# Starting the up-projection weight sums during the retention heads, with a shared mLSTM/weight-sum buffer, staged buffer hand-over and reordered PSUM pools

A Trainium2 kernel in Tile, reviewed for correctness before it was run.

## The reference

~~~python
import jax, jax.numpy as jnp
from jax import lax
import numpy as np
D_MODEL = 1024
BATCH = 1
SEQ = 1024
DEPTH = 1
DEC_BATCH = 8
DEC_SEQ = 8
PAST_LEN = 8192
PAGE_SIZE = 128
HEAD_DIM = 128
N_RET_HEADS = 4
N_ML_HEADS = 4
RET_W = N_RET_HEADS * HEAD_DIM
ML_W = N_ML_HEADS * HEAD_DIM
MIX_W = RET_W + ML_W
IN_COLS = 4 * RET_W + 4 * ML_W + 2 * N_ML_HEADS
D_FF = 2816
CONV_W = 3
CHUNK = 128
ROPE_BASE = 10000.0
EPS = 1e-6
M_INIT = -1e30
kernel_name = "retnet_mlstm_parallel_heads_convffn_step"
def rmsnorm(x, g):
    xf = x.astype(jnp.float32)
    y = xf * lax.rsqrt(jnp.mean(xf * xf, axis=-1, keepdims=True) + EPS)
    return (y * g.astype(jnp.float32)).astype(x.dtype)
def head_groupnorm(h, g):
    mu = jnp.mean(h, axis=-1, keepdims=True)
    var = jnp.mean(jnp.square(h - mu), axis=-1, keepdims=True)
    y = (h - mu) * lax.rsqrt(var + EPS)
    B, L, H, D = h.shape
    return y.reshape(B, L, H * D) * g.astype(jnp.float32)
def rotary(x, pos):
    D = x.shape[-1]
    freqs = ROPE_BASE ** (-jnp.arange(0, D, 2, dtype=jnp.float32) / D)
    ang = pos.astype(jnp.float32)[:, None] * freqs[None, :]
    cos = jnp.cos(ang)[None, :, None, :]
    sin = jnp.sin(ang)[None, :, None, :]
    x1, x2 = x[..., : D // 2], x[..., D // 2:]
    return jnp.concatenate([x1 * cos - x2 * sin, x1 * sin + x2 * cos], axis=-1)
def to_chunks(x, c):
    B, L, H = x.shape[:3]
    x = x.reshape((B, L // c, c, H) + x.shape[3:])
    return jnp.swapaxes(jnp.moveaxis(x, 1, 0), 2, 3)
def from_chunks(x):
    nc, B, H, c, D = x.shape
    x = jnp.moveaxis(jnp.swapaxes(x, 2, 3), 0, 1)
    return x.reshape(B, nc * c, H, D)
def retention_chunked(q, k, v, S0):
    L = q.shape[1]
    H = q.shape[2]
    c = min(CHUNK, L)
    lg = jnp.log(1.0 - 2.0 ** (-5.0 - jnp.arange(H, dtype=jnp.float32)))
    idx = jnp.arange(c)
    causal = idx[:, None] >= idx[None, :]
    expo = (idx[:, None] - idx[None, :]).astype(jnp.float32)[None] * lg[:, None, None]
    dmat = jnp.where(causal[None], jnp.exp(jnp.where(causal[None], expo, 0.0)), 0.0)
    xi = jnp.exp((idx + 1).astype(jnp.float32)[None, :] * lg[:, None])
    zeta = jnp.exp((c - 1 - idx).astype(jnp.float32)[None, :] * lg[:, None])
    chunk_decay = jnp.exp(c * lg)
    def step(S, inp):
        qc, kc, vc = inp
        scores = jnp.einsum('bhnd,bhmd->bhnm', qc, kc) * dmat[None]
        out = (jnp.einsum('bhnm,bhmv->bhnv', scores, vc)
               + jnp.einsum('bhnd,bhdv->bhnv', qc, S) * xi[None, :, :, None])
        S_new = (S * chunk_decay[None, :, None, None]
                 + jnp.einsum('bhmd,bhmv->bhdv', kc * zeta[None, :, :, None], vc))
        return S_new, out
    S_fin, outs = lax.scan(step, S0, (to_chunks(q, c), to_chunks(k, c), to_chunks(v, c)))
    return from_chunks(outs), S_fin
def mlstm_chunked(q, k, v, ig, fg, C0, n0, m0):
    L = q.shape[1]
    c = min(CHUNK, L)
    logf = jax.nn.log_sigmoid(fg)
    idx = jnp.arange(c)
    causal = idx[:, None] >= idx[None, :]
    ig_c = jnp.moveaxis(ig.reshape(ig.shape[0], L // c, c, ig.shape[2]), 1, 0).swapaxes(2, 3)
    lf_c = jnp.moveaxis(logf.reshape(logf.shape[0], L // c, c, logf.shape[2]), 1, 0).swapaxes(2, 3)
    def step(carry, inp):
        C, n, m = carry
        qc, kc, vc, ic, lfc = inp
        b = jnp.cumsum(lfc, axis=-1)
        logw = b[..., :, None] - b[..., None, :] + ic[..., None, :]
        logw = jnp.where(causal, logw, -jnp.inf)
        m_t = jnp.maximum(b + m[..., None], jnp.max(logw, axis=-1))
        w = jnp.exp(logw - m_t[..., None])
        inter = jnp.exp(b + m[..., None] - m_t)
        s = jnp.einsum('bhtd,bhsd->bhts', qc, kc) * w
        num = (jnp.einsum('bhts,bhsv->bhtv', s, vc)
               + inter[..., None] * jnp.einsum('bhvd,bhtd->bhtv', C, qc))
        den_dot = jnp.sum(s, axis=-1) + inter * jnp.einsum('bhd,bhtd->bht', n, qc)
        den = jnp.maximum(jnp.abs(den_dot), jnp.exp(-m_t))
        h = num / den[..., None]
        m_new = m_t[..., -1]
        wl = jnp.exp(b[..., -1:] - b + ic - m_new[..., None])
        decay = jnp.exp(b[..., -1] + m - m_new)
        C_new = decay[..., None, None] * C + jnp.einsum('bhsv,bhsd->bhvd', vc * wl[..., None], kc)
        n_new = decay[..., None] * n + jnp.einsum('bhs,bhsd->bhd', wl, kc)
        return (C_new, n_new, m_new), h
    (C_f, n_f, m_f), outs = lax.scan(
        step, (C0, n0, m0),
        (to_chunks(q, c), to_chunks(k, c), to_chunks(v, c), ig_c, lf_c))
    return from_chunks(outs), C_f, n_f, m_f
def decoder_layer(x, pos, S_ret, C, n, m, conv_buf,
                  pre_mix_g, w_in, b_g, ret_g, ml_g, w_out, post_mix_g,
                  pre_ffn_g, w_up, conv_w, conv_b, w_down, post_ffn_g):
    B, L, _ = x.shape
    f32 = jnp.float32
    h = rmsnorm(x, pre_mix_g)
    proj = (h @ w_in).astype(f32)
    o = 0
    def take(width):
        nonlocal o
        seg = proj[..., o:o + width]
        o += width
        return seg
    q_r = take(RET_W).reshape(B, L, N_RET_HEADS, HEAD_DIM)
    k_r = take(RET_W).reshape(B, L, N_RET_HEADS, HEAD_DIM)
    v_r = take(RET_W).reshape(B, L, N_RET_HEADS, HEAD_DIM)
    g_r = take(RET_W)
    q_m = take(ML_W).reshape(B, L, N_ML_HEADS, HEAD_DIM)
    k_m = take(ML_W).reshape(B, L, N_ML_HEADS, HEAD_DIM)
    v_m = take(ML_W).reshape(B, L, N_ML_HEADS, HEAD_DIM)
    o_m = take(ML_W)
    gates = take(2 * N_ML_HEADS) + b_g.astype(f32)
    i_pre, f_pre = gates[..., :N_ML_HEADS], gates[..., N_ML_HEADS:]
    scale = HEAD_DIM ** -0.5
    q_r = rotary(q_r, pos)
    k_r = rotary(k_r, pos) * scale
    ret_out, S_new = retention_chunked(q_r, k_r, v_r, S_ret.astype(f32))
    ret_y = head_groupnorm(ret_out, ret_g) * jax.nn.silu(g_r)
    ml_out, C_new, n_new, m_new = mlstm_chunked(
        q_m, k_m * scale, v_m, i_pre, f_pre,
        C.astype(f32), n.astype(f32), m.astype(f32))
    ml_y = head_groupnorm(ml_out, ml_g) * jax.nn.sigmoid(o_m)
    mix = jnp.concatenate([ret_y, ml_y], axis=-1).astype(x.dtype) @ w_out
    x = x + rmsnorm(mix, post_mix_g)
    h2 = rmsnorm(x, pre_ffn_g)
    up = h2 @ w_up
    padded = jnp.concatenate([conv_buf.astype(up.dtype), up], axis=1)
    conv = sum(padded[:, j:j + L] * conv_w[j] for j in range(CONV_W)) + conv_b
    new_buf = padded[:, L:]
    gate, val = conv[..., :D_FF], conv[..., D_FF:]
    ffn = (jax.nn.gelu(gate.astype(f32), approximate=True) * val.astype(f32)).astype(x.dtype) @ w_down
    x = x + rmsnorm(ffn, post_ffn_g)
    return x, S_new, C_new, n_new, m_new, new_buf
def setup_inputs(seed: int = 0) -> dict:
    key = jax.random.key(seed)
    ks = jax.random.split(key, 24)
    f32 = jnp.float32
    nrm = lambda k, shape, s: jax.random.normal(k, shape, f32) * s
    gain = lambda k, shape: 1.0 + 0.05 * jax.random.normal(k, shape, f32)
    f_bias = jnp.linspace(3.0, 6.0, N_ML_HEADS, dtype=f32)
    b_gates = jnp.concatenate([
        nrm(ks[0], (DEPTH, N_ML_HEADS), 0.01),
        f_bias[None] + nrm(ks[1], (DEPTH, N_ML_HEADS), 0.01)], axis=-1)
    return {
        "x_prompt": nrm(ks[2], (BATCH, SEQ, D_MODEL), 1.0),
        "x_sample": nrm(ks[3], (DEC_BATCH, DEC_SEQ, D_MODEL), 1.0),
        "state_ret": nrm(ks[4], (DEPTH, DEC_BATCH, N_RET_HEADS, HEAD_DIM, HEAD_DIM), 0.1),
        "state_mlstm_C": nrm(ks[5], (DEPTH, DEC_BATCH, N_ML_HEADS, HEAD_DIM, HEAD_DIM), 0.1),
        "state_mlstm_n": nrm(ks[6], (DEPTH, DEC_BATCH, N_ML_HEADS, HEAD_DIM), 0.1),
        "state_mlstm_m": nrm(ks[7], (DEPTH, DEC_BATCH, N_ML_HEADS), 1.0),
        "cache_ffn_conv": nrm(ks[8], (DEPTH, DEC_BATCH, CONV_W - 1, 2 * D_FF), 1.0),
        "pre_mix_gain": gain(ks[9], (DEPTH, D_MODEL)),
        "w_in": nrm(ks[10], (DEPTH, D_MODEL, IN_COLS), D_MODEL ** -0.5),
        "b_gates": b_gates,
        "ret_head_gain": gain(ks[11], (DEPTH, RET_W)),
        "mlstm_head_gain": gain(ks[12], (DEPTH, ML_W)),
        "w_out": nrm(ks[13], (DEPTH, MIX_W, D_MODEL), MIX_W ** -0.5),
        "post_mix_gain": gain(ks[14], (DEPTH, D_MODEL)),
        "pre_ffn_gain": gain(ks[15], (DEPTH, D_MODEL)),
        "w_up": nrm(ks[16], (DEPTH, D_MODEL, 2 * D_FF), D_MODEL ** -0.5),
        "conv_w": nrm(ks[17], (DEPTH, CONV_W, 2 * D_FF), CONV_W ** -0.5),
        "conv_b": nrm(ks[18], (DEPTH, 2 * D_FF), 0.02),
        "w_down": nrm(ks[19], (DEPTH, D_FF, D_MODEL), D_FF ** -0.5),
        "post_ffn_gain": gain(ks[20], (DEPTH, D_MODEL)),
    }
def reference(x_prompt, x_sample, state_ret, state_mlstm_C, state_mlstm_n, state_mlstm_m,
              cache_ffn_conv, pre_mix_gain, w_in, b_gates, ret_head_gain, mlstm_head_gain,
              w_out, post_mix_gain, pre_ffn_gain, w_up, conv_w, conv_b, w_down, post_ffn_gain):
    f32 = jnp.float32
    Bp, Lp, _ = x_prompt.shape
    Ls = x_sample.shape[1]
    pos_p = jnp.arange(Lp, dtype=jnp.int32)
    pos_s = PAST_LEN + jnp.arange(Ls, dtype=jnp.int32)
    yp, ys = x_prompt, x_sample
    out_Sp, out_Ss, out_Cp, out_Cs = [], [], [], []
    out_np, out_ns, out_mp, out_ms, out_bp, out_bs = [], [], [], [], [], []
    for l in range(DEPTH):
        params = (pre_mix_gain[l], w_in[l], b_gates[l], ret_head_gain[l], mlstm_head_gain[l],
                  w_out[l], post_mix_gain[l], pre_ffn_gain[l], w_up[l], conv_w[l], conv_b[l],
                  w_down[l], post_ffn_gain[l])
        S0 = jnp.zeros((Bp, N_RET_HEADS, HEAD_DIM, HEAD_DIM), f32)
        C0 = jnp.zeros((Bp, N_ML_HEADS, HEAD_DIM, HEAD_DIM), f32)
        n0 = jnp.zeros((Bp, N_ML_HEADS, HEAD_DIM), f32)
        m0 = jnp.full((Bp, N_ML_HEADS), M_INIT, f32)
        buf0 = jnp.zeros((Bp, CONV_W - 1, 2 * D_FF), x_prompt.dtype)
        yp, Sp, Cp, np_, mp, bp = decoder_layer(yp, pos_p, S0, C0, n0, m0, buf0, *params)
        ys, Ss, Cs, ns, ms, bs = decoder_layer(ys, pos_s, state_ret[l], state_mlstm_C[l],
                                               state_mlstm_n[l], state_mlstm_m[l],
                                               cache_ffn_conv[l], *params)
        out_Sp.append(Sp); out_Ss.append(Ss)
        out_Cp.append(Cp); out_Cs.append(Cs)
        out_np.append(np_); out_ns.append(ns)
        out_mp.append(mp); out_ms.append(ms)
        out_bp.append(bp); out_bs.append(bs)
    return (yp, ys,
            jnp.stack(out_Sp), jnp.stack(out_Ss),
            jnp.stack(out_Cp), jnp.stack(out_Cs),
            jnp.stack(out_np), jnp.stack(out_ns),
            jnp.stack(out_mp), jnp.stack(out_ms),
            jnp.stack(out_bp), jnp.stack(out_bs))
_drawn_inputs = setup_inputs
def setup_inputs(seed=0):
    import zlib
    import numpy as np
    out = dict(_drawn_inputs(seed))
    spreads = {}
    factors = {'conv_b': 3.383}
    for name, (base, spread) in spreads.items():
        noise = np.random.default_rng([zlib.crc32(name.encode()), seed]).standard_normal(out[name].shape)
        drawn = base * np.exp(spread * noise) if base else spread * noise
        out[name] = __import__('jax').numpy.asarray(drawn.astype(out[name].dtype))
    for name, factor in factors.items():
        out[name] = (out[name] * factor).astype(out[name].dtype)
    return out
~~~

## The kernel before

This version passed the check below.

Parts that the change does not touch are left out, as marked.

~~~python
import math
from contextlib import ExitStack, nullcontext
import numpy as np
import concourse.bass as bass
import concourse.tile as tile
from concourse import mybir
from concourse._compat import with_exitstack
F32 = mybir.dt.float32
F32R = mybir.dt.float32r
BF16 = mybir.dt.bfloat16
AF = mybir.ActivationFunctionType
ALU = mybir.AluOpType
P = 128
D = 1024
KT = D // P
LP = 1024
NB = 8
LS = 8
TS = NB * LS
T = LP + TS
CH = 128
NCH = LP // CH
Q = T // 4
BLK = tuple((Q * i, Q) for i in range(4))
PAST = 8192
NH = 4
DFF = 2816
JT = DFF // P
EPS = 1e-6
NEG = -1e30
SCALE = P ** -0.5
KH = JT // 2
HB = 2 * Q
PLAIN = 2
LG = [math.log1p(-(2.0 ** (-5 - h))) for h in range(NH)]
V_PREMIX, V_POSTMIX, V_PREFFN, V_POSTFFN, V_HEAD = 0, 8, 16, 24, 32
V_CW, V_CB, V_BG = 40, 40 + 132, 40 + 176
V_N = V_BG + 2
C_ID, C_BLK, C_RM, C_RMS = 0, 128, 136, 136 + 512
C_ZE, C_XI, C_XI2 = C_RMS + 256, C_RMS + 264, C_RMS + 300
C_N = C_XI2 + 36
X_NEG, X_NEGS, X_SEL = 0, 128, 192
X_N = 192 + 1024
def _tables():
# ... lines 45 to 72 left out
    pos = np.concatenate([np.arange(LP), np.tile(PAST + np.arange(LS), NB)]).astype(np.float32)
# ... lines 74 to 81 left out
def hybrid_layer_kernel(ctx: ExitStack, tc: tile.TileContext, a: dict, o: dict):
    nc = tc.nc
    PSUM = bass.MemoryType.PSUM
    pool = lambda name, **k: ctx.enter_context(tc.tile_pool(name=name, **k))
# ... lines 86 to 89 left out
    last = {}
    cp = pool("cp", bufs=1)
    bigp = pool("bigp", bufs=1)
    wp = pool("wp", bufs=2)
    dr = pool("dr", bufs=1, space=bass.MemoryType.DRAM)
    def slot(i, name, dt=F32R):
        return (bigp if i < 8 else fp).tile([P, 4, 2 * Q], dt, tag=f"x{i}", bufs=1, name=name)
# ... lines 97 to 100 left out
    def flat(name, i, **k):
        t = bigp.tile([P, KT * Q], F32, tag=f"f{i}", name=f"{name}{i}")
        return t.rearrange("p (k n) -> p k n", **k) if k else t
    def bank(p, cols, name, rows=P, dt=F32):
        t = p.tile([P, 512], dt, tag="bank", name=name)
        return t[:rows, :cols]
    def stage_w(src, name):
        st = wp.tile([P, 2 * HB], F32, tag="wst", name=f"st_{name}")[:, :D]
        nc.sync.dma_start(st, src)
        return st
    def split_w(st, name, p=None, tag="w"):
        p = p or wp
        hi = p.tile([P, D], F32R, tag=tag + "hi", name=f"wh_{name}")
        lo = p.tile([P, D], F32R, tag=tag + "lo", name=f"wl_{name}")
        return split_to(st, hi, lo)
    def split_to(x, hi, lo, eng=nc.vector, after=None):
        act, dve = after or (None, None)
        with tc.issue_after(act.ins) if act else nullcontext():
            nc.scalar.activation(hi, x, AF.Copy)
        with tc.issue_after(dve.ins) if dve and eng is nc.vector else nullcontext():
            eng.tensor_tensor(lo, x, hi.bitcast(F32), ALU.subtract)
        return hi, lo
    def load_w(src, name, p=None, tag="w"):
# ... lines 124 to 132 left out
    def rstd_small(out, v, w, name, shape):
        l = w.tile(shape, F32, tag="rs_l", name=f"l_{name}")
        nc.scalar.activation(l, v, AF.Ln)
        r = w.tile(shape, F32, tag="rs_r", name=f"r_{name}")
        last["exp"] = nc.scalar.activation(r, l, AF.Exp, scale=-0.5)
        t = w.tile(shape, F32, tag="rs_t", name=f"t_{name}")
# ... lines 139 to 141 left out
    vec = cp.tile([P, V_N], F32, name="vec")
    ones = cp.tile([P, P], F32, name="ones")
    nc.gpsimd.memset(ones, 1.0)
    eps = cp.tile([P, 1], F32, name="eps")
    nc.gpsimd.memset(eps, EPS)
    def rstd_block(ssq, out, l, r, name, after=None):
        n = out.shape[1]
        ps = bank(psB, n, f"ssqb_{name}")
        with tc.issue_after(after.ins) if after else nullcontext():
            for i, x in enumerate(ssq if type(ssq) is list else [ssq]):
                nc.tensor.matmul(ps, ones, x, start=i == 0, stop=type(ssq) is not list or i == len(ssq) - 1)
        nc.vector.tensor_scalar(out, ps, 1.0 / D, EPS, ALU.mult, ALU.add)
        nc.scalar.activation(l, ps, AF.Ln, scale=1.0 / D, bias=eps)
# ... lines 155 to 158 left out
    def gain_split(x, gain, ops, b):
        for k in range(KT):
            g = vec[:, gain + k:gain + k + 1]
            hi, lo = (t[:, k % 4, qcols(b)] for t in ops[k // 4])
            nc.scalar.activation(hi, x[:, k, :], AF.Copy, scale=g)
            nc.vector.scalar_tensor_tensor(lo, x[:, k, :], g, hi.bitcast(F32), ALU.mult, ALU.subtract)
    def square_sum(x, acc, sq):
        for k in range(KT):
            o_ = sq[k % 2] if k else acc
            if k:
                nc.gpsimd.tensor_tensor(o_, x[:, k, :], x[:, k, :], ALU.mult)
            else:
                nc.scalar.activation(o_, x[:, k, :], AF.Square)
            if k:
                nc.vector.tensor_tensor(acc, acc, o_, ALU.add)
    def xcols(b):
        o0, n = BLK[b]
        return a["x"][:, KT * o0:KT * (o0 + n)].rearrange("p (k n) -> p k n", k=KT)
    mixctx = ExitStack()
    psA = mixctx.enter_context(tc.tile_pool(name="psA", bufs=2, space=PSUM))
    psB = mixctx.enter_context(tc.tile_pool(name="psB", bufs=6, space=PSUM))
    mpool = lambda name, **k: mixctx.enter_context(tc.tile_pool(name=name, **k))
    mp = mpool("mp", bufs=1)
    cst = mp.tile([P, C_RM], F32, name="cst")
    tab = mp.tile([P, 3 * D], F32, name="tab")
    rc = lambda c, n, rows=P: tab[:rows, 2 * T + c - C_RM:2 * T + c - C_RM + n]
    rb = mp.tile([P, T], F32, name="rb")
    ident = cst[:, C_ID:C_ID + P]
    tokp = mpool("tokp", bufs=5)
    m2 = mpool("m2", bufs=2)
    def tok(name, rows=P, dt=F32):
        return tokp.tile([P, T], dt, tag="tok", name=name)[:rows, :]
    h = []
    xs = [flat("x", b, k=KT) for b in range(4)]
    rot = [tab[:, i * T:(i + 1) * T] for i in range(2)]
    nc.sync.dma_start(vec, a["vec"])
    first = (2 * NH, 2 * NH + 1)
    staged = [stage_w(a["wi"][first[0]], f"in{first[0]}")]
    for b in range(4):
        xb = xs[b]
        for k in range(0, KT, 2):
            nc.sync.dma_start(xb[:, k:k + 2, :], xcols(b)[:, k:k + 2, :])
        if b == 0:
            staged.append(stage_w(a["wi"][first[1]], f"in{first[1]}"))
        if b == 1:
            for i in range(2):
# ... lines 205 to 209 left out
    sums = [m2.tile([P, NB, 129], F32, tag=t, bufs=1, name=f"sums_{t}").rearrange("p s v -> p (s v)") for t in ("vx", "sb")]
    sqs = [m2.tile([P, Q], F32, tag="sw", name=f"sq{i}") for i in range(2)]
    for b in range(4):
        n = BLK[b][1]
        if b % 2 == 0:
            h.append(quadrants("h", b // 2))
        gain_split(xs[b], V_PREMIX, h[b // 2], b)
        nts.append(sums[b // 3][:, b % 3 * Q:(b % 3 + 1) * Q])
        square_sum(xs[b], nts[b], sqs)
    rcol = mp.tile([P, 9], F32, name="rcol")
# ... lines 220 to 224 left out
    def token_norms():
        ps = bank(psB, 9, "rcol")
        for c in range(9):
            m = CH if c < 8 else TS
# ... lines 229 to 231 left out
    idb = mp.tile([P, P], BF16, name="idb")
    negb = mp.tile([P, P], BF16, name="negb")
    vts = [mp.tile([P, 2, 129], F32, name=f"vts{i}") for i in range(3)]
    negsb = mp.tile([P, TS], BF16, name="negsb")
    qx = mp.tile([P, NB * (TS + LS)], F32, name="qx")
    nc.gpsimd.memset(qx, 0.0)
    qown = qx.rearrange("p (s t) -> p s t", s=NB)[:, :, :LS]
    sel = mp.tile([100, 2, NH, P], F32R, name="sel")
    gates = []
    def gate_proj():
        xst = m2.tile([P, X_SEL], F32, tag="vx", bufs=1, name="xst")
        nc.sync.dma_start(xst, a["cx"][:, :X_SEL])
        xsel = m2.tile([P, X_N - X_SEL], F32, tag="sb", bufs=1, name="xsel")
# ... lines 245 to 247 left out
        for t in vts:
            nc.gpsimd.memset(t[:, :, P:P + 1], 1.0)
        nc.vector.tensor_copy(negsb, xst[:, X_NEGS:X_NEGS + TS])
        nc.scalar.activation(sel, xsel[:100, :].rearrange("p (j h c) -> p j h c", j=2, h=NH), AF.Copy)
# ... lines 252 to 255 left out
        w = wp.tile([P, D], F32R, tag="whi", name="w_gates").rearrange("p (k c) -> p k c", k=KT)
        split_to(st[:, :, :64], w[:, :, :64], w[:, :, 64:])
        for b in range(4):
            o0, n = BLK[b]
            ps = bank(psA, n, f"gates{b}")
            for k in range(KT):
                for i, x in enumerate(h[b // 2][k // 4]):
                    nc.tensor.matmul(ps, w[:, k, :], x[:, k % 4, qcols(b)], start=k == i == 0,
                                     stop=k == KT - 1 and i == 1)
            gs = m2.tile([P, Q], F32, tag="sw", name=f"gs{b}")[:64, :n]
            nc.scalar.activation(gs, ps[64:, :], AF.Copy)
# ... lines 267 to 271 left out
    uihl = mp.tile([100, T], F32R, name="uihl")
    cols = mp.tile([P, 9, 3 * NH], F32, name="cols")
    small = mp.tile([NH, 4, 16], F32, name="small")
# ... lines 275 to 277 left out
    def put_rows(j, r):
        p0 = 64 * j
        nc.scalar.activation(uihl[p0:p0 + NH, :], r, AF.Copy)
        nc.vector.tensor_tensor(uihl[p0 + 32:p0 + 32 + NH, :], r, uihl[p0:p0 + NH, :].bitcast(F32), ALU.subtract)
    def gate_rows():
        fg, ig = gates
        stk = yT[2][:68, 0, :]
        nc.gpsimd.memset(stk, 0.0)
        e = stk[0:NH, :]
        nc.scalar.activation(e, fg, AF.Abs)
        nc.scalar.activation(e, e, AF.Exp, scale=-1.0)
        w1 = yT[2][:NH, 1, :]
        nc.vector.tensor_scalar(w1, e, 1.0, None, ALU.add)
        yield
        nc.vector.scalar_tensor_tensor(e, w1, -1.0, e, ALU.add, ALU.subtract)
        yield
        nc.scalar.activation(w1, w1, AF.Ln)
        rw = yT[3][:NH, 1, :]
        nc.scalar.activation(rw, w1, AF.Exp, scale=-1.0)
        nc.vector.tensor_tensor(e, e, rw, ALU.mult)
        yield
        nc.vector.tensor_tensor(w1, w1, e, ALU.subtract)
        yield
        lf = fg
        nc.vector.scalar_tensor_tensor(lf, fg, 0.0, w1, ALU.min, ALU.subtract)
        yield
        rst = e
        nc.gpsimd.memset(rst, 1.0)
        rp, rs_ = chunked(rst)
        nc.gpsimd.memset(rp[:, :, 0:1], 0.0)
        nc.gpsimd.memset(rs_[:, :, 0:1], 0.0)
        bb = w1
        nc.vector.tensor_tensor_scan(bb, rst, lf, 0.0, ALU.mult, ALU.add)
        yield
        nc.vector.memset(mst[:, 0:1], NEG)
        yield
        nc.sync.dma_start(mst[:, 8:16], a["m0"])
        mm = rw
        nc.vector.tensor_tensor_scan(mm[:, :LP], lf[:, :LP], ig[:, :LP], NEG, ALU.add, ALU.max)
        yield
        for s in range(NB):
            sl = slice(LP + s * LS, LP + (s + 1) * LS)
            nc.vector.tensor_tensor_scan(mm[:, sl], lf[:, sl], ig[:, sl], mst[:, 8 + s:9 + s], ALU.add, ALU.max)
        nc.scalar.activation(stk[0:NH, :], mm, AF.Exp, scale=-1.0)
        for (src, i0) in zip(chunked(mm), (0, 8)):
            nc.vector.tensor_copy(mend[:, i0:i0 + 8], src[:, :, src.shape[2] - 1])
        nc.vector.tensor_copy(mst[:, 1:8], mend[:, 0:7])
        yield
        nc.sync.dma_start(o["m"], mend)
        u = mm
        nc.vector.tensor_tensor(u, bb, mm, ALU.subtract)
        yield
        aa = bb
        nc.vector.tensor_tensor(aa, ig, bb, ALU.subtract)
        yield
        nc.scalar.activation(stk[64:64 + NH, :], aa, AF.Copy)
        nc.gpsimd.memset(uihl.bitcast(F32), 0.0)
        put_rows(0, u)
        for (src, i0) in zip(chunked(u), (0, 8)):
            nc.vector.tensor_copy(uend[:, i0:i0 + 8], src[:, :, src.shape[2] - 1])
        for (x, col) in ((u, mst), (aa, uend)):
            for (v, i0) in zip(chunked(x), (0, 8)):
                nc.vector.tensor_tensor(v, v, col[:, i0:i0 + 8].unsqueeze(2).broadcast_to([NH, 8, v.shape[2]]), ALU.add)
        nc.scalar.activation(stk[32:32 + NH, :], aa, AF.Exp)
        nc.scalar.activation(u, u, AF.Exp)
        put_rows(1, u)
        nc.vector.memset(cols, 0.0)
        yield
        for g in range(0, 9, 3):
            ps = bank(psB, 288, f"cols{g}").rearrange("p (i c) -> p i c", i=3)
            for i in range(3):
                c = g + i
                n = CH if c < 8 else TS
                nc.tensor.transpose(ps[:n, i, :68], stk[:, c * CH:c * CH + n], ident[:68, :68])
                nc.vector.tensor_copy(cols[:n, c, :].rearrange("p (j r) -> p j r", j=3),
                                      ps[:n, i, :].rearrange("p (j r) -> p j r", j=3)[:, :, :NH])
    yT = []
    def proj(*jobs, mid=None, done=None, banks=lambda i, b: psA):
        ws = [j[2] if len(j) > 2 else load_w(a["wi"][j[0]], f"in{j[0]}") for j in jobs]
        for b in range(4):
            pss = []
            for i, (w, j) in enumerate(zip(ws, jobs)):
                pss.append(bank(banks(i, b), BLK[b][1], f"in{j[0]}_{b}"))
                dense(pss[-1], w, h, b)
            if mid:
                mid(b)
            for ps, j in zip(pss, jobs):
                j[1](b, ps)
            if done:
                done(b)
    def evac_copy(t):
        def f(b, ps):
# ... lines 370 to 377 left out
    def evac_rot(t, name):
        def f(b, ps):
            o0, n = BLK[b]
            sw = m2.tile([P, Q], F32, tag="sw", name=f"sw_{name}{b}")[:, :n]
# ... lines 382 to 391 left out
    def early_gate(hid):
        def f(b, ps):
            o0, n = BLK[b]
            z = m2.tile([P, Q], F32, tag="sw", name=f"z_{hid}{b}")[:, :n]
            y = yT[hid // 2][:, hid % 2, o0:o0 + n]
            nc.vector.tensor_tensor(z, ps, rb[:, o0:o0 + n], ALU.mult)
            last["sigmoid"] = nc.scalar.activation(y, z, AF.Sigmoid)
            nc.vector.tensor_tensor(y, y, z, ALU.mult)
        return f
    def late_gate(hid):
        z = tok(f"z_{hid}")
        def f(b, ps):
            o0, n = BLK[b]
            zb = z[:, o0:o0 + n]
            y = yT[hid // 2][:, hid % 2, o0:o0 + n]
            nc.vector.tensor_tensor(zb, ps, rb[:, o0:o0 + n], ALU.mult)
            with tc.issue_after(last["exp"].ins):
                last["sigmoid"] = nc.scalar.activation(zb, zb, AF.Sigmoid)
            nc.vector.tensor_tensor(y, y, zb, ALU.mult)
        return f
    EARLY = (0, 1, 2, 3)
    early = []
    def mix_head(hd, ml):
        nm = ("m" if ml else "r") + str(hd)
        hid = hd + (NH if ml else 0)
        W = 129 if ml else P
        if hid == 0:
            vs = [tok(f"v_r{i}") for i in range(2)]
            proj(*((i, evac_copy(t), w) for i, t, w in zip(first, vs, wv)))
            early.extend(vs)
        v = early.pop(0) if early else tok(f"v_{nm}")
        q, k = tok(f"q_{nm}"), tok(f"k_{nm}")
        if ml:
            proj((16 + hd, evac_norm(q, 1.0)))
            proj((20 + hd, evac_norm(k, SCALE)))
            proj((24 + hd, evac_copy(v)))
        else:
            eq, ek = evac_rot(q, f"q{nm}"), evac_rot(k, f"k{nm}")
            if hd == 0:
                proj((0, eq), mid=pre_norm, banks=lambda i, b: psB)
                proj((NH, ek))
            else:
                proj((hd, eq))
                proj((NH + hd, ek))
            if hd == 0:
                token_norms()
                yT.extend(flat("yT", i, k=2) for i in range(4))
            if hd > 1:
                proj((2 * NH + hd, evac_copy(v)))
            if hd == 0:
                for i in range(NH):
                    proj((12 + i, early_gate(i)))
                log_exp_tables(last["sigmoid"])
        sb = m2.tile([P, NB, 129], F32, tag="sb", bufs=1, name=f"sb_{nm}")
        nc.sync.dma_start(sb[:, :, :P], a["sc" if ml else "sr"][hd].rearrange("p (s v) -> p s v", s=NB))
        if ml:
            nc.sync.dma_start(sb[:, :, P], a["sn"][hd])
        dec = m2.tile([P, 16], F32, tag="dec", name=f"dec_{nm}")
        def front(cs):
            c0, L, n = cs[0], len(cs), rows_of(cs[0])
            nmc = f"{nm}{c0}"
            px = bank(psB, 512, f"x_{nmc}").rearrange("p (j i n) -> p j i n", j=2, i=2)
            for i, c in enumerate(cs):
                nc.tensor.transpose(px[:n, 0, i, :], k[:, csl(c)], ident)
                nc.tensor.transpose(px[:n, 1, i, :], v[:, csl(c)], ident)
            kz = m2.tile([P, 2, P], F32, tag="kz", name=f"kz_{nmc}")
            if ml:
                nc.vector.tensor_tensor(kz[:n, :L], px[:n, 0, :L, :],
                                        cols[:n, c0:c0 + L, NH + hd].unsqueeze(2).broadcast_to([n, L, P]), ALU.mult)
            else:
                zc = C_ZE + hd + (0 if c0 < 8 else NH)
                nc.vector.tensor_scalar(kz[:n, :L], px[:n, 0, :L, :], rc(zc, 1, n), None, ALU.mult)
            vt = vts[0]
            vts.append(vts.pop(0))
            for i, c in enumerate(cs):
                nc.scalar.activation(vt[:n, i, :P], px[:n, 1, i, :], AF.Copy, scale=rcol[:n, c:c + 1])
            qs = None
            if ml:
                pb = bank(psB, 512, f"w_{nmc}").rearrange("p (j i n) -> p j i n", j=2, i=2)
                cs_ = slice(c0 * CH, c0 * CH + L * n)
                flat2 = lambda j: pb[:, j].rearrange("p i n -> p (i n)")[:, :L * n]
                ins = nc.tensor.matmul(flat2(1), sel[:, 1, hd, :], uihl[:, cs_], start=True, stop=True)
                with tc.issue_after(ins.ins):
                    nc.tensor.matmul(flat2(0), sel[:, 0, hd, :], uihl[:, cs_], start=True, stop=False)
                wt = m2.tile([P, 2, P], F32, tag="wt", name=f"wt_{nmc}")
                for i, c in enumerate(cs):
                    nc.tensor.matmul(pb[:, 0, i, :n], idb, negb if c < 8 else negsb, start=False, stop=i == L - 1)
                for i, c in enumerate(cs):
                    nc.scalar.activation(wt[:n, i, :n], pb[:n, 0, i, :n], AF.Exp,
                                         bias=cols[:n, c, 2 * NH + hd:2 * NH + hd + 1])
                if c0 < 8:
                    nc.vector.tensor_copy(dec[:, c0:c0 + L], pb[:, 1, :, n - 1])
                else:
                    nc.vector.tensor_copy(dec[:, 8:16],
                                          flat2(1).rearrange("p (s l) -> p s l", s=NB)[:, :, LS - 1])
                qs = m2.tile([P, 2, P], F32, tag="qs", name=f"qs_{nmc}")
                qv = q[:, c0 * CH:c0 * CH + L * n].rearrange("p (i n) -> p i n", i=L)
                nc.vector.tensor_tensor(qs[:, :L, :n], qv, pb[:, 1, :L, :n], ALU.mult)
                mk = wt[:n, :L, :n]
            else:
                m = rc(C_RM + hd * P, P) if c0 < 8 else rc(C_RMS + hd * TS, TS, TS)
                mk = m.unsqueeze(1).broadcast_to([n, L, n])
            ps = bank(psB, 2 * P, f"s_{nmc}").rearrange("p (i n) -> p i n", i=2)[:n, :L, :n]
            for i, c in enumerate(cs):
                nc.tensor.matmul(ps[:, i, :], k[:, csl(c)], q[:, csl(c)], start=True, stop=True)
            pt = m2.tile([P, 2, P], F32, tag="pt", name=f"pt_{nmc}")
            nc.vector.tensor_tensor(pt[:n, :L, :n], ps, mk, ALU.mult)
            return kz, vt, qs, pt
        def stats(on, po, i0, L, n, mv, name):
            nc.scalar.activation(on[:n, i0:i0 + L, :W], po, AF.Copy)
            for i in range(i0, i0 + L):
                st = m2.tile([P, 6], F32, tag="bn", name=f"bn_{name}{i}")
                nc.vector.bn_stats(st[:n], on[:n, i, :P])
                nc.vector.bn_aggr(mv[:n, i, :], st[:n])
        def finish(on, mv, c0, L, name):
            n = rows_of(c0)
            sh = [n, L]
            small = lambda tag: m2.tile([P, 4], F32, tag=tag, name=f"{tag}_{name}")[:n, :L]
            vv, A = small("vv"), small("A")
            if ml:
                den, rd = small("den"), small("rd")
                dd = on[:n, :L, P]
                nc.vector.scalar_tensor_tensor(den, dd, -1.0, dd, ALU.mult, ALU.max)
                nc.vector.tensor_tensor(den, den, cols[:n, c0:c0 + L, hd], ALU.max)
                nc.vector.reciprocal(rd, den)
                nc.vector.tensor_tensor(vv, mv[:n, :L, 1], rd, ALU.mult)
# ... lines 518 to 522 left out
            nc.vector.tensor_scalar(vv, vv, EPS, None, ALU.add)
            rstd_small(A, vv, m2, name, sh)
            nc.vector.tensor_tensor(A, A, rd, ALU.mult)
            ps = bank(psB, L * n, f"yt_{name}")
            for i in range(L):
                nc.vector.tensor_scalar(on[:n, i, :P], on[:n, i, :P], mv[:n, i, 0:1], A[:, i:i + 1],
                                        ALU.subtract, ALU.mult)
                nc.tensor.transpose(ps[:, i * n:(i + 1) * n], on[:n, i, :P], ident[:n, :n])
            y = yT[hid // 2][:, hid % 2, c0 * CH:c0 * CH + L * n]
            gain = vec[:, V_HEAD + hid:V_HEAD + hid + 1]
            if hid in EARLY:
                nc.vector.scalar_tensor_tensor(y, ps, gain, y, ALU.mult, ALU.mult)
            else:
                nc.scalar.activation(y, ps, AF.Copy, scale=gain)
        def sample(kz, vt, qs, pt):
            qv = qs[:, 0, :TS] if ml else q[:, LP:]
            nc.vector.tensor_copy(qown, qv.rearrange("p (s l) -> p s l", s=NB))
            po = bank(psB, W, f"o_{nm}8", rows=TS)
            nc.tensor.matmul(po, pt[:TS, 0, :TS], vt[:TS, 0, :W], start=True, stop=False)
            for i in range(NB):
                nc.tensor.matmul(po, qx[:, i * TS:(i + 1) * TS], sb[:, i, :W], start=False, stop=i == NB - 1)
            on = m2.tile([P, 4, 129], F32, tag="on", bufs=3, name=f"on_{nm}s")
            mv = m2.tile([P, 4, 2], F32, tag="mv", bufs=3, name=f"mv_{nm}s")
            stats(on, po.unsqueeze(1), 0, 1, TS, mv, f"{nm}s")
            vx = m2.tile([TS, NB, 129], F32, tag="vx", bufs=1, name=f"vx_{nm}")[:, :, :W]
            e = nc.vector if hid > 2 else nc.gpsimd
            e.tensor_tensor(vx, vt[:TS, 0, :W].unsqueeze(1).broadcast_to([TS, NB, W]),
                            cst[:TS, C_BLK:C_BLK + NB].unsqueeze(2).broadcast_to([TS, NB, W]), ALU.mult)
# ... lines 551 to 553 left out
            for j in range(0, NB, step):
                m = min(step, NB - j)
                up = bank(psB, m * W, f"us_{nm}{j}").rearrange("p (s v) -> p s v", s=m)
                nc.tensor.matmul(up, kz[:TS, 0, :], vx[:, j:j + m, :], start=True, stop=True)
                sj = sb[:, j:j + m, :W]
# ... lines 559 to 566 left out
        S = None
        g = math.exp(CH * LG[hd])
        group = {}
        def pair_of(c0, kz, vt, qs, pt):
            nonlocal S
            if c0 % 4 == 0:
                group["on"] = m2.tile([P, 4, 129], F32, tag="on", bufs=3, name=f"on_{nm}{c0}")
                group["mv"] = m2.tile([P, 4, 2], F32, tag="mv", bufs=3, name=f"mv_{nm}{c0}")
            on, mv = group["on"], group["mv"]
            pu = bank(psB, 2 * W, f"u_{nm}{c0}").rearrange("p (i n) -> p i n", i=2)
            po = bank(psB, 2 * W, f"o_{nm}{c0}").rearrange("p (i n) -> p i n", i=2)
            for i in range(2):
                nc.tensor.matmul(pu[:, i, :], kz[:, i, :], vt[:, i, :W], start=True, stop=True)
            prev = None
            for i in range(2):
                c = c0 + i
                with tc.issue_after(prev.ins) if prev else nullcontext():
                    prev = nc.tensor.matmul(po[:, i, :], pt[:, i, :], vt[:, i, :W], start=True, stop=c == 0)
                    if c:
                        prev = nc.tensor.matmul(po[:, i, :], qs[:, i, :] if ml else q[:, csl(c)], S,
                                                start=False, stop=True)
                S2 = m2.tile([P, 129], F32, tag="S", bufs=3, name=f"S_{nm}{c}")[:, :W]
# ... lines 589 to 592 left out
                                                   ALU.mult, ALU.add)
                S = S2
            stats(on, po, c0 % 4, 2, P, mv, f"{nm}{c0}")
            if c0 % 4 == 2:
                return lambda: finish(on, mv, c0 - 2, 4, f"{nm}{c0}")
        todo = None
        order = [[0, 1], [2, 3], [8], [4, 5], [6, 7]]
        ready = front(order[0])
        for i, cs in enumerate(order):
            cur, ready = ready, front(order[i + 1]) if i + 1 < len(order) else None
            done = sample(*cur) if cs == [8] else pair_of(cs[0], *cur)
            if todo:
                todo()
            todo = done
            next(rows, None)
        nc.sync.dma_start(o["cp" if ml else "sp"][hd], S)
        todo()
    sd = dr.tile([JT, P, 4, D // 2], F32, name="sd")
    def weight_sums():
        parts = [(j, c) for j in range(PLAIN, JT) for c in range(2)]
        cols = lambda c: slice(c * 256, c * 256 + 256)
        held = []
        def queued(f, *args):
            with tc.issue_after(last["sums"].ins) if "sums" in last else nullcontext():
                last["sums"] = f(*args)
        def fetch(i):
            if i < len(parts):
                j, c = parts[i]
                g = tab[:, i % 3 * D:(i % 3 + 1) * D].rearrange("p (b n) -> p b n", b=4)
                for q in range(2):
                    queued(nc.gpsimd.dma_start, g[:, q::2, :], a["wu"][j, q].rearrange("p (b n) -> p b n", b=2)[:, :, cols(c)])
                held.append(g)
        fetch(0)
        fetch(1)
        for i, (j, c) in enumerate(parts):
            g = held.pop(0)
            a11, a22, a12, a21 = (g[:, i, :] for i in range(4))
            for o_, x, y, op in ((a21, a11, a21, ALU.subtract), (a22, a22, a21, ALU.subtract),
                                 (a11, a22, a11, ALU.add), (a12, a12, a22, ALU.subtract)):
                queued(nc.gpsimd.tensor_tensor, o_, x, y, op)
            queued(nc.gpsimd.dma_start, sd[j][:, :, cols(c)], g)
            fetch(i + 2)
            if c:
                yield
    rows = iter(())
    for hd in range(NH):
        mix_head(hd, False)
        if hd == 0:
            gate_proj()
            rows = gate_rows()
    for _ in rows:
        pass
    rows = weight_sums()
    for hd in range(NH):
        mix_head(hd, True)
    for _ in rows:
        pass
    mx = []
    def mix_split(b):
        if b % 2 == 0:
            mx.append(quadrants("m", b // 2))
        o0, n = BLK[b]
        for k in range(0, KT, 2):
            hi, lo = (t[:, k % 4:k % 4 + 2, qcols(b)] for t in mx[b // 2][k // 4])
            x = yT[k // 2][:, :, o0:o0 + n]
            nc.scalar.activation(hi, x, AF.Copy)
            nc.vector.tensor_tensor(lo, x, hi.bitcast(F32), ALU.subtract)
    proj((28, late_gate(4)))
    proj((29, late_gate(5)))
    proj((30, late_gate(6)), (31, late_gate(7)), done=mix_split)
    log_exp_tables(last["sigmoid"])
    mixctx.close()
    psA = psB = pool("psF", bufs=8, space=PSUM)
    x1d = dr.tile([P, KT * T], F32, name="x1d")
    bd = dr.tile([KH, P, 7 * HB], F32, name="bd")
    BD = {n: i * HB for i, n in enumerate(("B11", "B21", "B22", "T1", "T3", "T4", "T2"))}
    def x1cols(b):
        o0, n = BLK[b]
        return x1d[:, KT * o0:KT * (o0 + n)].rearrange("p (k n) -> p k n", k=KT)
    UW = 2 + LP + 10 * NB
    CW = UW - 2
    fp = pool("fp", bufs=2)
    ttile = lambda name: fp.tile([P, 3 * Q], F32, tag="t", name=name)
    utile = lambda name, i, dt=F32: fp.tile([P, UW], dt, tag="Ux"[i % 2], name=name)
    wtag = [0]
# ... lines 678 to 683 left out
    def load_wo():
        m = len(wo)
        if m in (4, 6):
            wx.extend(slot(m + 4 + i, f"wo{'hl'[i]}{m}").rearrange("p k n -> p (k n)") for i in range(2))
        if m < 4:
            wo.append(load_w(a["wo"][m], f"out{m}", *wtile()))
        elif m < KT:
            hi, lo = (t[:, m % 2 * D:(m % 2 + 1) * D] for t in wx[-2:])
            wo.append(split_to(stage_w(a["wo"][m], f"out{m}"), hi, lo))
    wx = []
    load_wo()
    def out_proj(b, steps=()):
# ... lines 696 to 698 left out
        for i in range(KT):
# ... lines 700 to 708 left out
            if steps:
                steps.pop(0)()
        for f in steps:
            f()
        return [acc, *sq]
    def post_mix(b, t):
        xr, st = [], {}
        def first():
            for kh in range(2):
                x = slot(6 + kh, f"xr{kh}_{b}", F32).rearrange("p k n -> p (k n)") if b == 3 else utile(f"xr{kh}_{b}", 1)
                x = x[:, :4 * Q].rearrange("p (k n) -> p k n", k=4)
                nc.sync.dma_start(x, xcols(b)[:, 4 * kh:4 * kh + 4, :])
                xr.append(x)
            st["r"] = t[1]
            rstd_block(t[0], t[1], t[2], t[0], f"po{b}", last.get("fill"))
        def residual(kh):
            m = quarter(kh, b)
            nc.vector.tensor_tensor(m, m, st["r"].unsqueeze(1).broadcast_to([P, 4, Q]), ALU.mult)
            (nc.gpsimd if kh and b == 3 else nc.vector).tensor_tensor(m, m, xr[kh], ALU.add)
            nc.scalar.activation(xr[kh], m, AF.Square)
            nc.sync.dma_start(x1cols(b)[:, 4 * kh:4 * kh + 4, :], m)
# ... lines 730 to 739 left out
    X = {}
# ... lines 741 to 744 left out
    def combine(i, eng):
        q = {(kh, th): mo[kh][th][:, :, qcols(i)] for kh in range(2) for th in range(2)}
        eng.tensor_tensor(q[0, 0], q[0, 1], q[0, 0], ALU.subtract)
        nc.gpsimd.tensor_tensor(q[0, 1], q[1, 1], q[0, 1], ALU.subtract)
        eng.tensor_tensor(q[1, 1], q[1, 1], q[0, 0], ALU.subtract)
        nc.gpsimd.tensor_tensor(q[1, 0], q[1, 0], q[1, 1], ALU.subtract)
    def first_half(i):
        for kh, name in enumerate(("B1", "B2")):
            if i == 0:
                operands(name, 2 * kh)
            split(name, i, mo[kh][0][:, :, qcols(i)])
    def second_half(i):
        for kh, name in enumerate(("B4", "B3")):
            if i == 0:
                operands(name, 10 - 2 * kh)
# ... lines 760 to 766 left out
    cache = fp.tile([P, 2 * JT, 9, 2], F32, bufs=1, name="cache")
    nc.sync.dma_start(cache, a["cache"].rearrange("p (j s t) -> p j s t", j=2 * JT, s=9))
    seq = lambda v: v.rearrange("p (s t) -> p s t", s=NB)
    def weight_prep(j):
        plain = j < PLAIN
        ws = {}
        def parts(i, x, *names):
            p, tag = wtile()
            n = len(names) * D // 2
            hi = p.tile([P, D], F32R, tag=tag + "hi", name=f"wh_up{j}_{i}")[:, :n]
            lo = p.tile([P, D], F32R, tag=tag + "lo", name=f"wl_up{j}_{i}")[:, :n]
            split_to(x, hi, lo, nc.vector, (last["sq"], last["acc"]) if i in (1, 2) else None)
            for c, name in enumerate(names):
                cols = slice(c * D // 2, (c + 1) * D // 2)
                ws[name] = hi[:, cols], lo[:, cols]
        parts(0, stage_w(a["wu"][j, 0], f"up{j}_0"), "A11", "A12")
        if plain:
            parts(3, stage_w(a["wu"][j, 1], f"up{j}_1"), "A22", "A21")
            yield ws
            return
        yield ws
        sums = sd[j].rearrange("p b n -> p (b n)")
        for i, names in ((1, ("S1", "S2")), (2, ("S4", "S3"))):
            parts(i, stage_w(sums[:, (i - 1) * D:i * D], f"up{j}_{i}"), *names)
            yield
        st = fp.tile([P, D // 2], F32, tag="s1", bufs=1, name=f"st_up{j}_3")
        nc.sync.dma_start(st, a["wu"][j, 1][:, :D // 2])
        parts(3, st, "A22")
        yield
    def half(U, th, i):
        b = 2 * th + i
# ... lines 798 to 803 left out
    def up_products(j, ws):
        rows = []
        def begin():
            for c, jt in (("g", j), ("v", JT + j)):
                U = utile(f"U{c}{j}", j)
                nc.gpsimd.memset(U[:, 0:2], 0.0)
                nc.gpsimd.tensor_copy(seq(U[:, 2 + LP:UW])[:, :, 0:2], cache[:, jt, 1:, :])
                rows.append(U)
            return rows
        first = lambda i: half(rows[1], 0, i)[0][0]
        def add(U, th, i, ps, x=None):
            for o_, c in half(U, th, i):
                nc.vector.tensor_tensor(o_, o_ if x is None else c(x), c(ps), ALU.add)
        def add_s4(i, ps):
            for (o_, c), (x, _) in zip(half(rows[0], 1, i), half(rows[1], 1, i)):
                nc.vector.tensor_tensor(o_, x, c(ps), ALU.add)
        def add_s3(i, ps):
            add(rows[1], 1, i, ps)
            add(rows[1], 0, i, ps)
        prods = {
            "A11": ("B1", lambda i, ps: nc.scalar.activation(first(i), ps, AF.Copy)),
            "A12": ("B2", lambda i, ps: add(rows[0], 0, i, ps, first(i))),
            "S2": ("T2", lambda i, ps: add(rows[1], 0, i, ps)),
            "S1": ("T1", lambda i, ps: add(rows[1], 1, i, ps, first(i))),
# ... lines 828 to 867 left out
    norm, add0, add1, scale = post_mix(3, acc)
    def plain(j, ws, rows, b):
        ops = [X[n] for n in (("B1", "B2") if b < 2 else ("B4", "B3"))]
        for U, wn in zip(rows, (("A11", "A12"), ("A21", "A22"))):
# ... lines 872 to 913 left out
    X["T4"] = [bigp.tile([P, 4, 2 * Q], F32R, tag=f"f{i}", name=f"T4{'hl'[i]}") for i in range(2)]
# ... lines 915 to 933 left out
    SEQ = (("A11", "B11"), ("A12", "B21"), ("S3", "T3"), ("S2", "T2"), ("S1", "T1"), ("S4", "B22"), ("A22", "T4"))
    PLACE = {"A11": 0, "A21": 512, "A12": 1024, "A22": 1536, "S1": 0, "S3": 512, "S4": 1024, "S2": 512}
    LAST = len(SEQ) - 1
    SLOTS = (0, 1, 2, 3, 4, 5, 10, 11, 8, 9, 6)
    raw = [slot(i, f"wd{p}", F32).rearrange("p k n -> p (k n)") for p, i in enumerate(SLOTS)]
    ring_a = [p.tile([P, D], F32R, tag=tag, name=f"ra_{tag}{i}")
              for p, tags in ((wp, ("whi", "wlo")), (fp, ("dhi", "dlo"))) for i in range(2) for tag in tags]
    ring_b = [wp.tile([P, 2 * HB], F32R, tag="wst", name=f"rb{i}") for i in range(2)]
# ... lines 942 to 1099 left out
_OUTS = {
# ... lines 1101 to 1151 left out
def kernel(**inputs):
# ... lines 1153 to 1156 left out
    for name, v in _layout(inputs).items():
        arrays[f"in_{name}"] = v
        a[name] = nc.dram_tensor(f"in_{name}", v.shape, F32, kind="ExternalInput").ap()
    for name, shape in _OUTS.items():
        o[name] = nc.dram_tensor(f"out_{name}", shape, F32, kind="ExternalOutput").ap()
# ... lines 1162 to 1166 left out
~~~

## The change

The sums of up-projection weight blocks that GpSimd prepares in DRAM used to start only after all retention heads, in space left by the rotary and retention tables. This version starts them at the first retention head. It works first in a new tile `wq`, which the mLSTM heads later use for `wt` and `qs`, and moves into parts of `tab` as those tables fall out of use. It yields after every half-slab so that the work spreads evenly over the heads. It also opens `psB` before `psA` and projects the last two output gates one after the other.

~~~diff
--- before.py
+++ after.py
@@ -174,14 +174,15 @@
     def xcols(b):
         o0, n = BLK[b]
         return a["x"][:, KT * o0:KT * (o0 + n)].rearrange("p (k n) -> p k n", k=KT)
     mixctx = ExitStack()
+    psB = mixctx.enter_context(tc.tile_pool(name="psB", bufs=6, space=PSUM))
     psA = mixctx.enter_context(tc.tile_pool(name="psA", bufs=2, space=PSUM))
-    psB = mixctx.enter_context(tc.tile_pool(name="psB", bufs=6, space=PSUM))
     mpool = lambda name, **k: mixctx.enter_context(tc.tile_pool(name=name, **k))
     mp = mpool("mp", bufs=1)
     cst = mp.tile([P, C_RM], F32, name="cst")
     tab = mp.tile([P, 3 * D], F32, name="tab")
+    wq = mp.tile([P, 2, 2, 2 * P], F32, name="wq")
     rc = lambda c, n, rows=P: tab[:rows, 2 * T + c - C_RM:2 * T + c - C_RM + n]
     rb = mp.tile([P, T], F32, name="rb")
     ident = cst[:, C_ID:C_ID + P]
     tokp = mpool("tokp", bufs=5)
@@ -409,8 +410,9 @@
                 last["sigmoid"] = nc.scalar.activation(zb, zb, AF.Sigmoid)
             nc.vector.tensor_tensor(y, y, zb, ALU.mult)
         return f
     EARLY = (0, 1, 2, 3)
+    turns = {"wq": 0}
     early = []
     def mix_head(hd, ml):
         nm = ("m" if ml else "r") + str(hd)
         hid = hd + (NH if ml else 0)
@@ -440,8 +442,9 @@
                 proj((2 * NH + hd, evac_copy(v)))
             if hd == 0:
                 for i in range(NH):
                     proj((12 + i, early_gate(i)))
+                    next(wsums)
                 log_exp_tables(last["sigmoid"])
         sb = m2.tile([P, NB, 129], F32, tag="sb", bufs=1, name=f"sb_{nm}")
         nc.sync.dma_start(sb[:, :, :P], a["sc" if ml else "sr"][hd].rearrange("p (s v) -> p s v", s=NB))
         if ml:
@@ -472,9 +475,10 @@
                 flat2 = lambda j: pb[:, j].rearrange("p i n -> p (i n)")[:, :L * n]
                 ins = nc.tensor.matmul(flat2(1), sel[:, 1, hd, :], uihl[:, cs_], start=True, stop=True)
                 with tc.issue_after(ins.ins):
                     nc.tensor.matmul(flat2(0), sel[:, 0, hd, :], uihl[:, cs_], start=True, stop=False)
-                wt = m2.tile([P, 2, P], F32, tag="wt", name=f"wt_{nmc}")
+                wt, qs = (wq[:, turns["wq"] % 2, i].rearrange("p (i n) -> p i n", i=2) for i in range(2))
+                turns["wq"] += 1
                 for i, c in enumerate(cs):
                     nc.tensor.matmul(pb[:, 0, i, :n], idb, negb if c < 8 else negsb, start=False, stop=i == L - 1)
                 for i, c in enumerate(cs):
                     nc.scalar.activation(wt[:n, i, :n], pb[:n, 0, i, :n], AF.Exp,
@@ -483,9 +487,8 @@
                     nc.vector.tensor_copy(dec[:, c0:c0 + L], pb[:, 1, :, n - 1])
                 else:
                     nc.vector.tensor_copy(dec[:, 8:16],
                                           flat2(1).rearrange("p (s l) -> p s l", s=NB)[:, :, LS - 1])
-                qs = m2.tile([P, 2, P], F32, tag="qs", name=f"qs_{nmc}")
                 qv = q[:, c0 * CH:c0 * CH + L * n].rearrange("p (i n) -> p i n", i=L)
                 nc.vector.tensor_tensor(qs[:, :L, :n], qv, pb[:, 1, :L, :n], ALU.mult)
                 mk = wt[:n, :L, :n]
             else:
@@ -604,49 +607,56 @@
             if todo:
                 todo()
             todo = done
             next(rows, None)
+            if hid > 2 or i % 2:
+                next(wsums, None)
         nc.sync.dma_start(o["cp" if ml else "sp"][hd], S)
         todo()
     sd = dr.tile([JT, P, 4, D // 2], F32, name="sd")
     def weight_sums():
         parts = [(j, c) for j in range(PLAIN, JT) for c in range(2)]
         cols = lambda c: slice(c * 256, c * 256 + 256)
-        held = []
+        own = wq.rearrange("p a b n -> p (a b) n")
+        free = [tab[:, i * D:(i + 1) * D].rearrange("p (b n) -> p b n", b=4) for i in range(3)]
         def queued(f, *args):
             with tc.issue_after(last["sums"].ins) if "sums" in last else nullcontext():
                 last["sums"] = f(*args)
-        def fetch(i):
-            if i < len(parts):
+        def fetch(i, g):
+            j, c = parts[i]
+            for q in range(2):
+                queued(nc.gpsimd.dma_start, g[:, q::2, :], a["wu"][j, q].rearrange("p (b n) -> p b n", b=2)[:, :, cols(c)])
+        def stretch(i0, i1, tiles, ahead):
+            for i in range(i0, min(i0 + ahead, i1)):
+                fetch(i, tiles[(i - i0) % len(tiles)])
+            for i in range(i0, i1):
                 j, c = parts[i]
-                g = tab[:, i % 3 * D:(i % 3 + 1) * D].rearrange("p (b n) -> p b n", b=4)
-                for q in range(2):
-                    queued(nc.gpsimd.dma_start, g[:, q::2, :], a["wu"][j, q].rearrange("p (b n) -> p b n", b=2)[:, :, cols(c)])
-                held.append(g)
-        fetch(0)
-        fetch(1)
-        for i, (j, c) in enumerate(parts):
-            g = held.pop(0)
-            a11, a22, a12, a21 = (g[:, i, :] for i in range(4))
-            for o_, x, y, op in ((a21, a11, a21, ALU.subtract), (a22, a22, a21, ALU.subtract),
-                                 (a11, a22, a11, ALU.add), (a12, a12, a22, ALU.subtract)):
-                queued(nc.gpsimd.tensor_tensor, o_, x, y, op)
-            queued(nc.gpsimd.dma_start, sd[j][:, :, cols(c)], g)
-            fetch(i + 2)
-            if c:
+                g = tiles[(i - i0) % len(tiles)]
+                if ahead == 0:
+                    fetch(i, g)
+                a11, a22, a12, a21 = (g[:, n, :] for n in range(4))
+                for o_, x, y, op in ((a21, a11, a21, ALU.subtract), (a22, a22, a21, ALU.subtract),
+                                     (a11, a22, a11, ALU.add), (a12, a12, a22, ALU.subtract)):
+                    queued(nc.gpsimd.tensor_tensor, o_, x, y, op)
+                queued(nc.gpsimd.dma_start, sd[j][:, :, cols(c)], g)
+                if 0 < ahead and i + ahead < i1:
+                    fetch(i + ahead, tiles[(i + ahead - i0) % len(tiles)])
                 yield
+        yield from stretch(0, 10, [own], 0)
+        yield from stretch(10, 14, [free[0], free[1], own], 2)
+        yield from stretch(14, len(parts), free, 2)
+    wsums = weight_sums()
     rows = iter(())
     for hd in range(NH):
         mix_head(hd, False)
         if hd == 0:
             gate_proj()
             rows = gate_rows()
     for _ in rows:
         pass
-    rows = weight_sums()
     for hd in range(NH):
         mix_head(hd, True)
-    for _ in rows:
+    for _ in wsums:
         pass
     mx = []
     def mix_split(b):
         if b % 2 == 0:
@@ -658,9 +668,10 @@
             nc.scalar.activation(hi, x, AF.Copy)
             nc.vector.tensor_tensor(lo, x, hi.bitcast(F32), ALU.subtract)
     proj((28, late_gate(4)))
     proj((29, late_gate(5)))
-    proj((30, late_gate(6)), (31, late_gate(7)), done=mix_split)
+    proj((30, late_gate(6)))
+    proj((31, late_gate(7)), done=mix_split)
     log_exp_tables(last["sigmoid"])
     mixctx.close()
     psA = psB = pool("psF", bufs=8, space=PSUM)
     x1d = dr.tile([P, KT * T], F32, name="x1d")
~~~

## The check

The check is the build for the chip, then a run in the instruction-level simulator with its race detector on. The run must end, and the outputs must be finite and agree with the reference within bounds. The ways it can end:

A. it passes
B. a data race: two accesses to the same memory (SBUF, PSUM or DRAM) that nothing orders, a PSUM bank conflict among them
C. a semaphore race: a wait that different increments can meet, or an increment or clear that is not ordered with a wait and can change what the wait sees
D. deadlock or hang: instructions wait on each other for ever, whether the build finds the cycle, the simulator stops, or the run times out
E. NaN or inf turns up in an output or on the way
F. wrong values: finite, but they differ from the reference by more than the check allows
G. a read of memory that was never written or still holds another tile's data, or an access out of bounds
H. the build refuses the kernel: no space, an operand or instruction that the hardware rules do not allow, or a check of the builder such as low-precision accumulation
I. the chip stops the program with an error

## The review, before the run

**Space and PSUM.** `wq` is 2·2·256 fp32, or 4 KiB per partition. The removed `wt` and `qs` tags took 2 tags × 2 buffers × 1 KiB, so SBUF use is unchanged. PSUM is still 6 + 2 banks, and the pools close in reverse order. Safe.

**`wq` in the mLSTM heads.** `turns["wq"] % 2` alternates two pairs. Only `cur` and `ready` are live at once, so two pairs suffice. Each `wt` and `qs` region is written before it is read, over the same rows and columns. The last weight-sum use of `own` is part 12, in retention head 3. Safe.

**Split gate projections.** `mix_split` runs as `done` of job 31, after job 30 has finished all four blocks. `yT[3]` is therefore complete for each block it reads. Safe.

**GpSimd order and `sd`.** `queued` chains same-engine operations in trace order. Loads, sums and stores touch tracked tiles, so reuse of `own` waits for its store. The final `for _ in wsums` drains all 40 parts before `sd` is used. No cycle or race found.

**Yields against the life of `tab`.** This needs counting.
- Head 0 calls `next(wsums)` four times, after the early gates.
- Heads 0 to 2 call it at i = 1 and 3, which is six more. The ten calls finish `stretch(0, 10, [own], 0)` exactly.
- Head 3 has `hid > 2`, so it calls at all five values of i. Calls 11 to 14 perform parts 10 to 13 in `free[0]`, `free[1]` and `own`. Those columns, 0 to 2047 of `tab`, hold only rotary tables, whose last reader is head 3's q/k evacuation. Safe.
- Call 15 comes at i = 4, still inside head 3. It enters `stretch(14, len(parts), free, 2)`, fetches 14 and 15, computes 14, and then runs `fetch(i + ahead, ...)` for part 16 before its `yield`. Its tile is `tiles[(16 - 14) % 3]`, which is `free[2]`.

`free[2]` is columns 2048 to 3071 of `tab`. The retention constants seen through `rc` start at 2T = 2176. `C_XI` lies at 2176 + 776 = 2952 and `C_XI2` at 2988 to 3023. Both fall in block 3 of `free[2]`, which receives A21 weights.

**Who still reads them.** The masks and zeta are read by `front`, whose last call for head 3 is at i = 3. The last `finish` is different. At i = 4, `pair_of(6, ...)` returns `lambda: finish(on, mv, c0 - 2, 4, ...)`, stored by `todo = done`. It runs at `todo()` after the loop, hence after call 15.

The retention branch of `finish` is among the omitted lines. However, `rd` is used for both kinds of head in `nc.vector.tensor_tensor(A, A, rd, ALU.mult)`, and `po` carries no xi factor. The 36-column tables (9 chunks × 4 heads) fit only this use: `C_XI2` scales the variance and `C_XI` becomes `rd`. `cst` stops at `C_RM`, so these reads must go through `tab`.

Tile preserves the trace order of these conflicting accesses to `tab`, so this is no race. The DMA write is ordered before the read, and `finish` receives weights in place of xi and xi².

**Result.** The weights are about ±0.03 with random sign. `vv` becomes variance times such a number plus 1e-6, which is negative for about half of the 512 entries covering chunks 4 to 7. `rstd_small` then applies `AF.Ln` to negative numbers, which gives NaN. The NaN passes through Exp and `A` into `on` and the transpose, then through the output projection into the prompt output. If Ln of a negative number were modelled as finite, the values would still be wrong.

The old code created `weight_sums()` only after every retention head, so it never met this case.

**Least trusted place:** the boundary 14 in the stretches against five calls in head 3. With 15 parts in that stretch, `free[2]` would stay untouched until head 3 had ended.

A 8%, B 3%, C 1%, D 4%, E 66%, F 14%, G 2%, H 2%, I 0%.

Forecast: E

## The result

The version produced NaN or inf.

~~~text
NonfiniteError: dt.float32@vv_r36_3516_set:[[4, 128], [1, 4]]_acted has 246 nan elements, 48.046875%
~~~

## The repair

A later version passed the same check. Against the failing version:

~~~diff
--- before.py
+++ after.py
@@ -636,20 +636,20 @@
                 a11, a22, a12, a21 = (g[:, n, :] for n in range(4))
                 for o_, x, y, op in ((a21, a11, a21, ALU.subtract), (a22, a22, a21, ALU.subtract),
                                      (a11, a22, a11, ALU.add), (a12, a12, a22, ALU.subtract)):
                     queued(nc.gpsimd.tensor_tensor, o_, x, y, op)
                 queued(nc.gpsimd.dma_start, sd[j][:, :, cols(c)], g)
                 if 0 < ahead and i + ahead < i1:
                     fetch(i + ahead, tiles[(i + ahead - i0) % len(tiles)])
                 yield
         yield from stretch(0, 10, [own], 0)
-        yield from stretch(10, 14, [free[0], free[1], own], 2)
-        yield from stretch(14, len(parts), free, 2)
+        yield from stretch(10, 15, [free[0], free[1], own], 2)
+        yield from stretch(15, len(parts), free, 2)
     wsums = weight_sums()
     rows = iter(())
     for hd in range(NH):
         mix_head(hd, False)
         if hd == 0:
             gate_proj()
             rows = gate_rows()
     for _ in rows:
         pass
~~~

## Why

The fault is a live-range error. The generator `weight_sums()` refills part of `tab` one step before its last reader has been emitted.

The refilled columns are those of `free[2]`, which are columns 2·1024 to 3071 of `tab`. The accessor `rc` puts the retention constants at `2 * T + c - C_RM`, with 2T = 2176. With `C_RM` = 136, `C_RMS` = 648 and `C_XI` = 912, the columns of `C_XI` begin at 2952. Those of `C_XI2` run from 2988 to 3023. Both lie in the last 256-column block of `free[2]`.

The count of `next` calls gives the order of events.
- Retention head 0 makes four calls, one after each early gate.
- Heads 0 to 2 make two calls each, at `i` = 1 and 3. That makes ten calls, which use up `stretch(0, 10, [own], 0)`.
- Head 3 has `hid > 2` and calls at all five values of `i`. Its first four calls run parts 10 to 13.
- Its fifth call, at `i` = 4, enters `stretch(14, len(parts), free, 2)`. It fetches parts 14 and 15, sums part 14, and reaches `fetch(i + ahead, tiles[(i + ahead - i0) % len(tiles)])` with `i + ahead` = 16. The index is (16 − 14) % 3 = 2, so raw weights are loaded into `free[2]`.

At `i` = 4, `pair_of` for chunks 6 and 7 has returned `lambda: finish(on, mv, c0 - 2, 4, f"{nm}{c0}")`. The line `todo = done` holds it, and it is emitted by `todo()` after the loop, behind the fifth call. The load is therefore earlier in trace order than the reads in `finish`. Tile keeps that order, so there is no race: the reads simply get weights.

The tool's message names this place. The name `vv_r36` is the tag `vv` with `nm` = r3 and `c0` = 6, which is the held `finish` of head 3. Its shape is 128 rows by 4 chunks, 512 elements, and 246 of 512 is 48.046875%. Weights of random sign used as a factor on the variance make about half of `vv` negative. The next reader of `vv` in `rstd_small` is `nc.scalar.activation(l, v, AF.Ln)`, which fits the suffix `_acted`.

The repair changes only the boundary, from 14 to 15. The mixed stretch now runs parts 10 to 14 in `free[0]`, `free[1]`, `own`, `free[0]` and `free[1]`, and the fifth call of head 3 ends with part 14. `free[2]` is first written by the sixteenth call, for part 17, at `i` = 0 of the first mLSTM head. That is after head 3's `todo()`, so the load is now ordered behind the reads. This cures the fault, because the overwrite before the last read no longer exists. The two edited lines carry the same boundary, so that each part runs once, and nothing else was edited.

The later version passed with the new pool order, the `wq` sharing and the split of jobs 30 and 31 all unchanged, so those parts of the change did not cause the failure.

Two things are not settled. The retention branch of `finish` is among lines left out, so the exact expression that reads `C_XI2` is inferred from the size of the table and from the message. The message also does not show whether the NaN would have reached an output, because the run stopped at this point.

## On a chip

It would do harm on a chip as well: the load into `free[2]` is ordered before the reads in `finish`, so the normalisation of retention head 3 for chunks 4 to 7 would use weights in place of its constants and the prompt output would be wrong. This rests on the code; nothing shown states what the chip's Ln gives for a negative input.

## The review in hindsight

The forecast was right in letter and in place. The deciding step was to count the calls of `next` through all four retention heads and then follow the fifteenth call past its own part: "Its tile is `tiles[(16 - 14) % 3]`, which is `free[2]`." The review then set that call against the held `finish`, which "runs at `todo()` after the loop, hence after call 15", and turned the column ranges into numbers.

The retention branch of `finish` was among the omitted lines. The review inferred from the 36-column tables that `C_XI2` scales the variance, and the tool's `vv_r36` with 48% NaN agrees with that. Its closing remark, that 15 would keep `free[2]` untouched until head 3 had ended, is the boundary of the repair, but its wording "15 parts in that stretch" is loose: 15 is the end index, and the mixed stretch then holds five parts. No other flaw appears in the argument.

## What to carry to other kernels

When a background generator is moved earlier and takes over space from tables, count its steps against the last reader of each column range, and include the prefetch that runs ahead of the part being summed. Look for deferred work, such as a lambda emitted after the loop, because it can be the last reader even when the loop body looks finished. Tile orders conflicting accesses to tracked tiles as the code writes them, so an overwrite placed too early is not reported as a race; here it appeared as NaN in a later activation.
